# A change to a kernel

A Trainium2 kernel in raw Bass. Each change is traced through the code before it is run; then its result is given, and at the end why.

## The inputs

From the reference program:

~~~python
D_MODEL = 2048
BATCH = 1
SEQ = 512
DEPTH = 1
DEC_BATCH = 8
DEC_SEQ = 4
PAST_LEN = 4096
PAGE_SIZE = 128
D_MIX = D_MODEL
D_GLA = D_MIX // 2
GLA_HEADS = 4
GLA_DK = D_GLA // 2 // GLA_HEADS
GLA_DV = D_GLA // GLA_HEADS
GLA_RANK = 16
GLA_TAU = 16.0
GLA_CHUNK = 64
D_CONV = D_MIX // 4
CONV_W = 3
D_CM = D_MIX // 4
CM_HEADS = 4
CM_HD = D_CM // CM_HEADS
CM_CHUNK = 128
D_FF = ((8 * D_MODEL + 3 * 256 - 1) // (3 * 256)) * 256
EPS = 1e-6
IN_SIZES = (GLA_HEADS * GLA_DK, GLA_HEADS * GLA_DK, D_GLA, D_GLA, GLA_RANK,
            D_CONV, D_CONV, D_CONV, D_CM, D_CM)
D_IN = sum(IN_SIZES)
kernel_name = "hybrid_gla_shortconv_chunkmlp_step"
_drawn_inputs = setup_inputs
def setup_inputs(seed: int = 0) -> dict:
    key = jax.random.key(seed)
    ks = jax.random.split(key, 24)
    nrm = lambda k, s: jax.random.normal(k, s, dtype=jnp.float32)
    return {
        "x_prompt": nrm(ks[0], (BATCH, SEQ, D_MODEL)),
        "x_sample": nrm(ks[1], (DEC_BATCH, DEC_SEQ, D_MODEL)),
        "state_gla": nrm(ks[2], (DEPTH, DEC_BATCH, GLA_HEADS, GLA_DK, GLA_DV)),
        "state_conv": nrm(ks[3], (DEPTH, DEC_BATCH, CONV_W - 1, D_CONV)),
        "norm1_g": 1.0 + 0.05 * nrm(ks[4], (DEPTH, D_MODEL)),
        "w_in": nrm(ks[5], (DEPTH, D_MODEL, D_IN)) * D_MODEL ** -0.5,
        "w_a2": nrm(ks[6], (DEPTH, GLA_RANK, GLA_HEADS * GLA_DK)) * GLA_RANK ** -0.5,
        "b_a": 0.1 * nrm(ks[7], (DEPTH, GLA_HEADS * GLA_DK)),
        "gla_g": 1.0 + 0.05 * nrm(ks[8], (DEPTH, D_GLA)),
        "conv_w": nrm(ks[9], (DEPTH, CONV_W, D_CONV)) * CONV_W ** -0.5,
        "conv_b": 0.01 * nrm(ks[10], (DEPTH, D_CONV)),
        "cm_ln_g": 1.0 + 0.05 * nrm(ks[11], (DEPTH, D_CM)),
        "cm_ln_b": 0.01 * nrm(ks[12], (DEPTH, D_CM)),
        "cm_ws": 0.1 * nrm(ks[13], (DEPTH, CM_HEADS, CM_CHUNK, CM_CHUNK)),
        "cm_bs": 1.0 + 0.1 * nrm(ks[14], (DEPTH, CM_HEADS, CM_CHUNK)),
        "w_out": nrm(ks[15], (DEPTH, D_MIX, D_MODEL)) * D_MIX ** -0.5,
        "norm2_g": 1.0 + 0.05 * nrm(ks[16], (DEPTH, D_MODEL)),
        "w_gate": nrm(ks[17], (DEPTH, D_MODEL, D_FF)) * D_MODEL ** -0.5,
        "w_up": nrm(ks[18], (DEPTH, D_MODEL, D_FF)) * D_MODEL ** -0.5,
        "w_down": nrm(ks[19], (DEPTH, D_FF, D_MODEL)) * D_FF ** -0.5,
        "final_g": 1.0 + 0.05 * nrm(ks[20], (D_MODEL,)),
    }
def setup_inputs(seed=0):
    import zlib
    import numpy as np
    out = dict(_drawn_inputs(seed))
    spreads = {}
    factors = {'gla_g': 3.239, 'conv_b': 8.0, 'cm_ln_b': 5.759, 'cm_bs': 3.194, 'norm2_g': 2.826}
    for name, (base, spread) in spreads.items():
        noise = np.random.default_rng([zlib.crc32(name.encode()), seed]).standard_normal(out[name].shape)
        drawn = base * np.exp(spread * noise) if base else spread * noise
        out[name] = __import__('jax').numpy.asarray(drawn.astype(out[name].dtype))
    for name, factor in factors.items():
        out[name] = (out[name] * factor).astype(out[name].dtype)
    return out
~~~

## The kernel

This version passes the check below. Parts that the changes do not touch are left out, as marked.

~~~python
from contextlib import ExitStack
import concourse.bass as bass
from concourse import mybir
F32 = mybir.dt.float32
F32R = mybir.dt.float32r
I32 = mybir.dt.int32
ALU = mybir.AluOpType
ACT = mybir.ActivationFunctionType
P = 128
D = 2048
KT = D // P
TP = 512
DB, DS = 8, 4
TS = DB * DS
T = TP + TS
QB = P + DS
TH = T // 2
HEADS, DK, DV, RANK = 4, 128, 256, 16
CHUNK = 64
# ... lines 20 to 24 left out
T_Q, T_K, T_CV, T_CU, T_V, T_CONV, T_R, N_IN = 1, 5, 9, 13, 17, 25, 37, 45
HK = KT // 2
CH = HK * P
# ... lines 28 to 39 stand in the diff
C11, C22, C12, C21 = range(4)
PARTS = ((0, 0), (1, 1), (0, 1), (1, 0))
T_OF = (0, 3, 1, 2)
T_LAST = HK - 1
MIX_ORDER = list(range(HK, KT)) + list(range(HK))
# ... lines 45 to 55 left out
BLOCKS = tuple((a * TH + at, skip, w) for a in range(2)
# ... lines 57 to 61 left out
A_KINDS = ("var1", "z", "b", "mu", "var_cm", "vvt", "p", "s", "on")
V_KINDS = A_KINDS + ("kdt", "zc", "vt", "qs")
def mixer_plan():
# ... lines 65 to 70 left out
    order = [piece for c in sorted(plan) for piece in plan[c]]
    return plan, order
class Count:
    def __init__(self):
        self.n = 0
# ... lines 76 to 82 stand in the diff
            return ctx.enter_context(nc.sbuf_tensor(name, shape, dt))
        def sem(name):
            return ctx.enter_context(nc.semaphore(name))
# ... lines 86 to 93 left out
        w_hi = sb("w_hi", [P, RING, CH], F32R)
        w_lo = sb("w_lo", [P, RING, CH], F32R)
# ... lines 96 to 102 left out
        with ExitStack() as late:
            sg_hi = late.enter_context(nc.sbuf_tensor("sg_hi", [P, 3, HK, TH], F32R))
            sg_lo = late.enter_context(nc.sbuf_tensor("sg_lo", [P, 3, HK, TH], F32R))
            hst = late.enter_context(nc.sbuf_tensor("hst", [P, 4, T], F32))
            w_22 = late.enter_context(nc.sbuf_tensor("w_22", [P, CH], F32))
            w_12 = late.enter_context(nc.sbuf_tensor("w_12", [P, CH], F32))
            w_s = late.enter_context(nc.sbuf_tensor("w_s", [P, CH], F32))
        with ExitStack() as states:
# ... lines 111 to 116 stand in the diff
        vs4 = sb("vs4", [P, HEADS * DV], F32R)
        kd4 = sb("kd4", [P, HEADS * DK], F32R)
        S = sb("S", [P, HEADS, DV])
        with nc.sbuf_tensor("alw", [P, KT, P], F32R) as alw:
# ... lines 121 to 139 left out
        mxf = mix[:].rearrange("p k t -> p (k t)")
# ... lines 141 to 155 left out
        acc = [ctx.enter_context(nc.psum_tensor(f"acc{i}", [P, 2, 512], F32)) for i in range(2)]
        g01 = ctx.enter_context(nc.psum_tensor("g01", [P, 2, 512], F32))
        g23 = ctx.enter_context(nc.psum_tensor("g23", [P, 2, 512], F32))
        g = [g01[:, 0, :], g01[:, 1, :], g23[:, 0, :], g23[:, 1, :]]
        w_11, w_21 = w_raw[:, 0, :], w_raw[:, 1, :]
        pa, pb, pc, pd = acc[1], acc[0], g01, g23
        opf_hi, opf_lo = (o[:].rearrange("p k t -> p (k t)").rearrange("p (f k t) -> p f k t", f=4, k=HK)
                          for o in (op_hi, op_lo))
        xg = trf.rearrange("p (i b t) -> p i b t", i=HK, b=4)
        hid = tmp[:].rearrange("p a t -> p (a t)").rearrange("p (b t) -> p b t", b=4)
# ... lines 166 to 169 left out
        w_t = hsf[:, 4 * TH:4 * TH + CH]
# ... lines 171 to 176 stand in the diff
            return acc[t % 2][:, :, 0:TH]
# ... lines 178 to 183 left out
        w_landed = [sem(f"w_landed{i}") for i in range(RAW)]
        hi_ready = sem("hi_ready")
        lo_ready = sem("lo_ready")
# ... lines 187 to 189 left out
        op_h = sem("op_h")
        op_rdy = sem("op_rdy")
        sq_done = sem("sq_done")
        sq_add = sem("sq_add")
        chunk_done = sem("chunk_done")
        acc_free = sem("acc_free")
        inter = sem("inter")
        post_v = sem("post_v")
# ... lines 198 to 210 left out
        mix_done = sem("mix_done")
        s0_split_h = sem("s0_split_h")
        s0_split = sem("s0_split")
# ... lines 214 to 219 stand in the diff
        std_done = sem("std_done")
        rstd_ok = sem("rstd_ok")
        h_out = sem("h_out")
        h_in = [sem(f"h_in{i}") for i in range(BATCHES)]
# ... lines 224 to 228 left out
        t_rdy = sem("t_rdy")
# ... lines 230 to 256 left out
        stored = sem("stored")
        plan, order = mixer_plan()
        def number(piece):
            return order.index(piece) + 1
# ... lines 261 to 271 stand in the diff
            return PAIRS_H[(s - FT) // BATCHES]
        def block_of(s, idx):
            return (w_11, w_s[:], w_s[:], w_12[:], w_11 if s <= FT else w_t, w_s[:], w_22[:])[idx]
# ... lines 275 to 278 left out
        def _(sp):
            def load(slot, src, c, cols=CH):
                if not isinstance(c, int) or c >= 4:
                    sp.wait_ge(hi_ready, c - 3)
                    sp.wait_ge(lo_ready, c - 3)
                sp.dma_start(w_raw[:, slot % RAW, 0:cols], src).then_inc(w_landed[slot % RAW], 16)
# ... lines 285 to 292 left out
            for i in range(2, 8):
                load_x(i)
                if i in (3, 5):
                    load(4 + i // 4, w_in[2 + i // 4], 4 + i // 4)
            for dst, src in ((idn[:], ident), (triu[:], tri), (mA[:], maskA), (mS[2 * TS:], maskS), (bm[:], bmask),
# ... lines 298 to 303 stand in the diff
                sp.wait_ge(post_v, parts(V_KINDS, ("s", i + 2)))
                sp.dma_start(s0_dram(gla_s, i), S0[:, i % 2, :]).then_inc(s0_out[i % 2], 16)
            def load_s0(i, again=0):
                if again and i >= 2:
                    sp.wait_ge(s0_out[i % 2], 16 * (i // 2))
# ... lines 309 to 314 left out
            for c in range(6, C_OUT):
# ... lines 316 to 325 left out
                if c == S_AT[-1] + 8:
                    sp.wait_ge(post_v, parts(V_KINDS, ("p", PAIRS - 1)))
                    sp.dma_start(gla_p.rearrange("h d e -> d h e"), S[:]).then_inc(stored, 16)
                    sp.wait_ge(inter, number(("s", 9)))
# ... lines 330 to 335 stand in the diff
                elif pairs_of(s) == 4:
                    src = w_d4[4 * (s - FT - 2 * BATCHES) + j]
                else:
                    src = w_d3[4 * (s - FT) + j]
                if s == 0:
                    if j < 2:
                        sp.wait_ge(hi_ready, C_ST - 3 + j)
                        sp.wait_ge(lo_ready, C_ST - 3 + j)
# ... lines 344 to 347 left out
                else:
                    sp.wait_ge(lo_ready, split(NP * (s - 1) + 4 + j))
                sp.dma_start((w_11, w_21, w_22[:], w_12[:])[j][:, 0:columns(s)], src).then_inc(blk_in[j], 16)
            def spill_h(i):
                sp.wait_ge(acc_free, N_IN + 2 * i + 2)
                sp.dma_start(h_dram[:, 2 * i:2 * i + 2, :], hst[:, 2 * (i % 2):2 * (i % 2) + 2, :]).then_inc(h_out, 16)
            def spill_hidden(j):
                sp.wait_ge(hf_rdy, j + 1)
                for d, t in zip(hf_dram, (hf_hi, hf_lo)):
                    sp.dma_start(d.rearrange("f p j t -> p f j t")[:, :, j, :], t[:].bitcast(F32)).then_inc(hf_out, 16)
            def load_form(c, p):
                j, h, e = PAIR_AT[c], PAIRS_H[c], 4 * (c % 2)
                for d, t in zip(hf_dram, (form_hi, form_lo)):
                    sp.dma_start(t[p][:, e:e + h, :].bitcast(F32), d[HID_FORM[p], :, j:j + h, :])\
# ... lines 362 to 377 stand in the diff
            sp.wait_ge(mix_done, 8)
            sp.dma_start(conv_o, cst[:]).then_inc(stored, 16)
            for s in range(1, FT):
# ... lines 381 to 387 stand in the diff
                if s % 2 == 0 and s >= 4:
# ... lines 389 to 391 left out
            sp.wait_ge(hf_out, 32 * PAIRS_H[0])
# ... lines 393 to 458 left out
        def _(act):
            own, took = Count(), Count()
            def chain(ins):
                ins.then_inc(a_own, 1)
                act.wait_ge(a_own, own.up())
# ... lines 464 to 467 left out
            def split_hi(c, slot):
                act.wait_ge(w_landed[slot % RAW], landed(c, slot))
                if not isinstance(c, int) or c >= 6:
                    act.wait_ge(chunk_done, c - 3)
                nc.scalar.copy(w_hi[:, slot % RING, :], w_raw[:, slot % RAW, :]).then_inc(hi_ready, 1)
# ... lines 473 to 560 left out
            def evac(t):
                if T_CV <= t < T_V:
                    j = t - T_CV
                    take()
                    m = mix[:, 12 + j if t < T_CU else 4 + j, :]
                    nc.scalar.activation(m, m, ACT.Gelu).then_inc(gelu_done, 1)
# ... lines 567 to 581 stand in the diff
                if c % 2 and c > 5:
                    evac(c // 2)
# ... lines 584 to 586 left out
                if c == OSQ_AT:
                    act.wait_ge(post_v, parts(V_KINDS, ("s", 9)))
                    act.wait_ge(post_v, parts(V_KINDS, ("p", PAIRS - 1)))
                    out_squares(0)
# ... lines 591 to 599 stand in the diff
                nc.scalar.activation(tmp[:, n % 2, :], src, ACT.Square).then_inc(hsq_done, 1)
# ... lines 601 to 608 stand in the diff
                nc.scalar.copy(sg_hi[:, 1:3, i, :], xg[:, i, 2:4, :]).then_inc(sg_h, 1)
            def last_single_hi(i):
                act.wait_ge(xg_done, KT - 1 + i)
                b = slice(0, 1) if i == 0 else slice(1, 3)
# ... lines 613 to 619 stand in the diff
                return slice(s % 2, s % 2 + 1) if s < FT else slice(0, 2)
            def bank_read(s, piece):
                act.wait_ge(c_read, 4 * s + piece + (1 if s < FT else 5))
            def to_sbuf(out, bank, s, ready):
                nc.scalar.copy(out[:, sides(s)], bank[:, sides(s), 0:TH]).then_inc(ready, 1)
            def seed_d(s):
                bank_read(s, C21)
                nc.scalar.copy(pd[:, sides(s), 0:TH], pb[:, sides(s), 0:TH]).then_inc(seeded_d, 1)
# ... lines 628 to 667 left out
            def finish_part(i):
# ... lines 669 to 674 left out
                act.wait_ge(part_sq, i + 1)
# ... lines 676 to 701 stand in the diff
            form_t_hi(2, 0, HK, 3 * HK + 1)
# ... lines 703 to 746 left out
        def _(pe):
# ... lines 748 to 755 left out
            def chunk(c, slot, t, par, ks, start, stop, rhs_hi=op_hi, rhs_lo=op_lo, ready=None):
                pe.wait_ge(hi_ready, c - 1)
                pe.wait_ge(lo_ready, c - 1)
                if start and not isinstance(t, int) or start and t > 2:
                    pe.wait_ge(acc_free, t - 1)
                for j, k in enumerate(ks):
                    if ready is not None:
                        ready(k)
                    last = products(par, slot, j, k, start and j == 0, stop and j == len(ks) - 1, rhs_hi, rhs_lo)
                last.then_inc(chunk_done, 1)
# ... lines 766 to 801 left out
            def piece(kind, i):
# ... lines 803 to 903 left out
                last.then_inc(inter, 1)
            for c in range(3, C_OUT):
                if c > 3:
                    t, half = c // 2, c % 2
# ... lines 908 to 925 stand in the diff
                pe.wait_ge(lo_ready, c - 1)
                fresh = idx < 2
                for q in sides:
                    out = banks[idx][:, q, 0:TH]
                    at = (q * h if len(sides) > 1 else 0)
                    for j in range(h):
                        if ready is not None:
                            ready(j)
                        w_h = w_hi[:, slot, (at + j) * P:(at + j + 1) * P]
# ... lines 935 to 941 left out
            def quad(c, n, s, first=False, second=False):
                side = (n // NP) % 2
                for idx in range(NP):
# ... lines 945 to 948 left out
                            def ready(j):
                                if j == 0:
                                    pe.wait_ge(sg_rdy, T_LAST)
                                if j == T_LAST:
                                    pe.wait_ge(sg_rdy, T_LAST + 1)
# ... lines 954 to 963 left out
# ... lines 964 to 982 stand in the diff
                        nc.tensor.matmul(pd[:, 0, 0:TH], w_hi[:, C_ST % RING, 0:P], form_hi[0][:, 0, :], start=True,
                                         stop=True, skip_group_check=True)
# ... lines 985 to 1041 left out
        def _(dve):
            own, took = Count(), Count()
            def chain(ins):
                ins.then_inc(v_own, 1)
                dve.wait_ge(v_own, own.up())
            def take():
                dve.wait_ge(a_to_v, took.up())
            def f32(ap):
                return ap.bitcast(F32)
            def split_lo(c, slot):
                dve.wait_ge(hi_ready, c - 1)
                nc.vector.tensor_tensor(w_lo[:, slot % RING, :], w_raw[:, slot % RAW, :],
                                        f32(w_hi[:, slot % RING, :]), ALU.subtract).then_inc(lo_ready, 1)
# ... lines 1055 to 1307 left out
            def evac(t):
# ... lines 1309 to 1324 left out
                elif t < T_R:
# ... lines 1326 to 1333 left out
                    if part == 2:
                        nc.vector.tensor_tensor(mix[:, 8 + i, :], mix[:, 8 + i, :], tmp[:, 0, :], ALU.mult)\
                            .then_inc(mix_done, 1)
                else:
                    i = t - T_R
                    normalised(two(tmp[:, i % 2, :]), acc[t % 2])
                    dve.wait_ge(acc_free, t + 1)
                    dve.nop().then_inc(v_to_a, 1)
# ... lines 1342 to 1358 stand in the diff
                for kind, i in plan.get(c, ()):
                    if kind in V_KINDS:
                        post(kind, i)
                if c == OSQ_AT:
                    out_square_sum(0)
# ... lines 1364 to 1372 stand in the diff
                    dve.wait_ge(h_out, 8 * m - 16)
                nc.vector.tensor_tensor(two(hst[:, m % 4, :]), acc[(N_IN + m) % 2][:, :, 0:TH], two(trunk[:, m, :]),
                                        ALU.add).then_inc(acc_free, 1)
            def add_square(n):
                before = n + 1 if n < KT else n + 2
                dve.wait_ge(hsq_done, n + 1)
                dve.wait_ge(hsq_add, before)
                nc.vector.tensor_tensor(rstd[:], rstd[:], tmp[:, n % 2, :], ALU.add).then_inc(hsq_add, 1)
# ... lines 1381 to 1386 left out
            def forms(i):
                dve.wait_ge(xg_done, 2 * i + 2)
                dve.wait_ge(sg_h, i + 1)
                nc.vector.tensor_tensor(sg_lo[:, 0, i, :], xg[:, i, 0, :], f32(sg_hi[:, 0, i, :]), ALU.subtract)
                nc.vector.tensor_tensor(sg_lo[:, 1:3, i, :], xg[:, i, 2:4, :], f32(sg_hi[:, 1:3, i, :]), ALU.subtract)\
                    .then_inc(sg_rdy, 1)
                dve.wait_ge(sg_rdy, i + 1)
                differences(xg[:, i], t_made, 3 * i)
# ... lines 1395 to 1406 left out
            def form_t_lo(f, at, end, n):
                dve.wait_ge(t_hi, n)
                nc.vector.tensor_tensor(opf_lo[:, f, at:end], xg[:, at:end, T_OF[f], :], f32(opf_hi[:, f, at:end]),
                                        ALU.subtract).then_inc(t_rdy, 1)
# ... lines 1411 to 1510 left out
            def hidden_t_lo(q):
                dve.wait_ge(ht_hi, q // 2 + 1)
                nc.vector.tensor_tensor(hf_lo[:, 3:7, :], hid, f32(hf_hi[:, 3:7, :]), ALU.subtract).then_inc(hf_rdy, 1)
            dve.wait_ge(acc_free, N_IN)
            nc.vector.memset(rstd[:], 0.0).then_inc(hsq_add, 1)
            dve.wait_ge(x_back, 16 * 4)
# ... lines 1517 to 1537 stand in the diff
                    split_lo(c + 4, c + 4)
                else:
                    if c + 4 == C_ST:
                        sum_block(0, 0)
                    block_lo(0, c + 4 - C_ST)
# ... lines 1543 to 1568 stand in the diff
            sum_block(1, 1)
# ... lines 1570 to 1642 left out
            scale(1, pb, range(0, 4, 2))
            diagonal(0, 2)
# ... lines 1645 to 1651 stand in the diff
def kernel(**inputs):
    import numpy as np
# ... lines 1654 to 1658 left out
    def tiles(w):
        k, m = w.shape
        return w.reshape(2, k // P // 2, P, m // P, P).transpose(3, 0, 2, 1, 4).reshape(m // P * 2, P, -1)
    x = np.concatenate([a["x_prompt"].reshape(TP, D), a["x_sample"].reshape(TS, D)])
    w = a["w_in"][0]
    parts, at = [], 0
# ... lines 1665 to 1670 left out
    wo = a["w_out"][0].reshape(KT, P, D)[MIX_ORDER].reshape(D, D)
    def blocks(w):
        k, m = w.shape
        return w.reshape(k // (2 * P), 2, P, m // P, P).transpose(3, 1, 2, 0, 4).reshape(m // P * 2, P, -1)
# ... lines 1675 to 1682 stand in the diff
            (("norm1_g", D), ("norm2_g", D), ("final_g", D), ("gla_g", HEADS * DV), ("conv_w", 512), ("conv_b", 512),
             ("cm_ln_g", 512), ("cm_ln_b", 512)) for j in range(a[n].size // size)]
    ws = a["cm_ws"][0]
    wsbd = np.zeros((TS, 4, TS), ws.dtype)
# ... lines 1687 to 1689 left out
    tri = ((s <= t) & (s // CHUNK == t // CHUNK)) / 16.0
    tri_s = ((s <= t) & (s // DS == t // DS))[:, :TS] / 16.0
    arrays = {
# ... lines 1693 to 1702 stand in the diff
        "wsbd": wsbd,
        "bs": a["cm_bs"][0].reshape(4 * P),
# ... lines 1705 to 1708 left out
        "maskA": np.tile(s % CHUNK <= t[:, :CHUNK], (1, HEADS)).astype(np.int32),
        "maskS": np.tile(((s <= t) & (s // DS == t // DS))[:TS, :TS], (1, HEADS)).astype(np.int32),
# ... lines 1711 to 1725 left out
~~~

## The check

Each version is built for the chip and then run in the instruction-level simulator with its race detector on. The run must end, and the outputs must be finite and agree with the reference within bounds. A version can fail by a data race, a semaphore race, a deadlock, NaN or inf, wrong values, a read of memory that it has not written, or a refusal by the build. The simulator fills memory that was never written with NaN and refuses most reads of bytes that still belong to an earlier tile.

## Change 1, to the kernel above

~~~diff
--- before.py
+++ after.py
@@ -28,12 +28,14 @@
 RING = 4
 RAW = 2
 C_OUT = 2 * N_IN
-C_ST = C_OUT + 2 * KT
 NP = 7
+HP = HK // 2
 PAIRS_H = (3, 3, 4, 4, 4, 4)
 PAIR_AT = tuple(sum(PAIRS_H[:c]) for c in range(len(PAIRS_H)))
 NCH = len(PAIRS_H)
 BATCHES = KT // 4
+C_B = C_OUT + NP * BATCHES
+C_ST = C_B + KT
 NS = FT + NCH * BATCHES
 HID_FORM = (0, 3, 6, 1, 4, 2, 5)
 TAIL = NS - BATCHES
@@ -76,7 +78,7 @@
     def up(self):
         self.n += 1
         return self.n
-def build(nc, xT, w_alr, w_in, w_out, w_gu, w_d4, w_d3, vecs, wa2, wm, wsbd, bs, s0, cbuf, ident, tri, maskA, maskS,
+def build(nc, xT, w_alr, w_in, w_oa, w_out, w_gu, w_d4, w_d3, vecs, wa2, wm, wsbd, bs, s0, cbuf, ident, tri, maskA, maskS,
           bmask, yT, gla_p, gla_s, conv_o, cmv):
     with ExitStack() as ctx:
         def sb(name, shape, dt=F32):
@@ -111,6 +113,10 @@
             s0_hi = states.enter_context(nc.sbuf_tensor("s0_hi", [P, 2, 4 * DV], F32R))
             s0_lo = states.enter_context(nc.sbuf_tensor("s0_lo", [P, 2, 4 * DV], F32R))
             qm = states.enter_context(nc.sbuf_tensor("qm", [P, DB * QB + TS], F32R))
+        with ExitStack() as late:
+            late.enter_context(nc.sbuf_tensor("mix_head", [P, KT, T], F32))
+            fa_hi = late.enter_context(nc.sbuf_tensor("fa_hi", [P, 3, HP, TH], F32R))
+            fa_lo = late.enter_context(nc.sbuf_tensor("fa_lo", [P, 3, HP, TH], F32R))
         mix = sb("mix", [P, KT, T])
         kd = sb("kd", [P, 4, HEADS * DK])
         ov = sb("ov", [3 * TS, HEADS * DV])
@@ -171,6 +177,11 @@
         sq4 = [b.rearrange("p (q t) -> p q t", q=2) for b in (tmp[:, 0, :], tmp[:, 1, :], gate, up)]
         form_hi = (sg_hi[:, 0], opf_hi[:, 0], opf_hi[:, 1], sg_hi[:, 1], opf_hi[:, 2], sg_hi[:, 2], opf_hi[:, 3])
         form_lo = (sg_lo[:, 0], opf_lo[:, 0], opf_lo[:, 1], sg_lo[:, 1], opf_lo[:, 2], sg_lo[:, 2], opf_lo[:, 3])
+        mg = mxf[:, HK * T:].rearrange("p (i b t) -> p i b t", i=HP, b=4)
+        ta_hi, ta_lo = ([o[:, f // 2, HP * (f % 2):HP * (f % 2) + HP] for f in range(4)] for o in (opf_hi, opf_lo))
+        mixform_hi = (fa_hi[:, 0], ta_hi[0], ta_hi[1], fa_hi[:, 1], ta_hi[2], fa_hi[:, 2], ta_hi[3])
+        mixform_lo = (fa_lo[:, 0], ta_lo[0], ta_lo[1], fa_lo[:, 1], ta_lo[2], fa_lo[:, 2], ta_lo[3])
+        aside = hid.rearrange("p (q r) t -> p q r t", q=2)
         h_dram = nc.dram_tensor("h_dram", (P, KT, T), F32).ap()
         hf_dram = [nc.dram_tensor(f"hf_dram{i}", (NP, P, FT // 2, TH), F32).ap() for i in range(2)]
         def accv(t):
@@ -214,6 +225,18 @@
         s0_in = [sem(f"s0_in{i}") for i in range(2)]
         s0_out = [sem(f"s0_out{i}") for i in range(2)]
         x_back = sem("x_back")
+        blk_a_in = [sem(f"blk_a_in{i}") for i in range(4)]
+        fa_h = sem("fa_h")
+        fa_rdy = sem("fa_rdy")
+        ta_made = sem("ta_made")
+        ta_h = sem("ta_h")
+        ta_rdy = sem("ta_rdy")
+        sa_made = sem("sa_made")
+        seeded_a = sem("seeded_a")
+        p5_aside = sem("p5_aside")
+        u1_aside = sem("u1_aside")
+        seeded_da = sem("seeded_da")
+        ca_read = sem("ca_read")
         hsq_done = sem("hsq_done")
         hsq_add = sem("hsq_add")
         var_done = sem("var_done")
@@ -261,11 +284,17 @@
         def parts(kinds, piece):
             return sum(p[0] in kinds for p in order[:number(piece)])
         def landed(c, slot):
-            return c * 8 - 8 * (slot % RAW)
+            return (c if c < C_OUT else c - NP * BATCHES) * 8 - 8 * (slot % RAW)
         def done(n):
             return C_ST + n + 1
         def split(n):
             return C_ST + n - 1
+        def done_a(n):
+            return C_OUT + n + 1
+        def split_a(n):
+            return C_OUT + n - 1
+        def block_a(idx):
+            return (w_11, w_s[:], w_s[:], w_12[:], w_11, w_s[:], w_22[:])[idx]
         def rows(b):
             return trunk[:, 4 * b:4 * b + 4, :].rearrange("p (q r) (t c) -> p q r t c", r=2, t=2)
         def pairs_of(s):
@@ -298,6 +327,18 @@
                              (wa2s, wa2), (wmm, wm), (wsb[:], wsbd), (bsb, bs.partition_broadcast(P)),
                              (cbs[:], cbuf)):
                 sp.dma_start(dst, src).then_inc(mid_in, 16)
+            def load_mix_block(s, j):
+                if s == 0:
+                    if j < 2:
+                        sp.wait_ge(hi_ready, C_OUT - 3 + j)
+                        sp.wait_ge(lo_ready, C_OUT - 3 + j)
+                elif j % 2:
+                    sp.wait_ge(sa_made, 4 * s - 1 + j // 2)
+                    if s == 1 and j == 3:
+                        sp.wait_ge(lo_ready, split_a(3))
+                else:
+                    sp.wait_ge(lo_ready, split_a(NP * (s - 1) + 4 + j))
+                sp.dma_start((w_11, w_21, w_22[:], w_12[:])[j], w_oa[4 * s + j]).then_inc(blk_a_in[j], 16)
             def s0_dram(t, i):
                 return t[i // 2, i % 2]
             def store_s0(i):
@@ -330,6 +371,12 @@
                     for i in range(4):
                         sp.dma_start(trunk[:, 4 * i:4 * i + 4, :], xT[:, 4 * i:4 * i + 4, :]).then_inc(x_back, 16)
                 load(c, w_in[c - 2], c)
+                if c == C_OUT - 4:
+                    sp.wait_ge(stored, 16)
+                    for i in range(2):
+                        sp.wait_ge(s0_out[i], 16 * 4)
+                if c in (C_OUT - 3, C_OUT - 2):
+                    load_mix_block(0, c - C_OUT + 5)
             def load_block(s, j):
                 if s < FT:
                     src = w_gu[4 * s + j]
@@ -362,16 +409,19 @@
                         .then_inc(form_in[p], 16)
             def load_h(b):
                 sp.dma_start(trunk[:, 4 * b:4 * b + 4, :], h_dram[:, 4 * b:4 * b + 4, :]).then_inc(h_in[b], 16)
-            sp.wait_ge(stored, 16)
-            for i in range(2):
-                sp.wait_ge(s0_out[i], 16 * 4)
-            for c in range(C_OUT, C_ST):
-                load(c, w_out[c - C_OUT], c)
-                if c >= C_OUT + 10 and (c - C_OUT - 10) % 4 == 0:
-                    spill_h((c - C_OUT - 10) // 4)
+            load_mix_block(0, 0)
+            load_mix_block(0, 1)
+            for s in range(1, BATCHES):
+                for j in (1, 3, 0, 2):
+                    load_mix_block(s, j)
+            for c in range(C_B, C_ST):
+                load(c, w_out[c - C_B], c)
+                if c >= C_B + 7 and (c - C_B - 7) % 2 == 0:
+                    spill_h((c - C_B - 7) // 2)
                 if c in (C_ST - 4, C_ST - 3):
                     load_block(0, c - C_ST + 6)
             load_block(0, 0)
+            spill_h(5)
             load_block(0, 1)
             spill_h(6)
             spill_h(7)
@@ -381,7 +431,7 @@
                 for j in (1, 3, 0, 2):
                     load_block(s, j)
                 if s == 2:
-                    sp.wait_ge(t_rdy, 5)
+                    sp.wait_ge(t_rdy, 9)
                     sp.wait_ge(h_out, 16 * HK)
                     load_h(0)
                     load_h(1)
@@ -567,15 +617,59 @@
                 elif t >= T_R:
                     silu(t - T_R)
             def op_hi_tile(k):
-                act.wait_ge(mix_done, 8 if k < 8 else k + 1)
+                act.wait_ge(mix_done, k + 1)
+                act.wait_ge(chunk_done, C_OUT)
                 nc.scalar.copy(op_hi[:, k, :], mix[:, MIX_ORDER[k], :]).then_inc(op_h, 1)
+            def mix_single_hi():
+                act.wait_ge(mix_done, 8)
+                act.wait_ge(post_v, parts(V_KINDS, order[-1]))
+                act.wait_ge(inter, number(order[-1]))
+                act.wait_ge(stored, 16)
+                for i in range(2):
+                    act.wait_ge(s0_out[i], 16 * 4)
+                nc.scalar.copy(fa_hi[:, 0], mg[:, :, 0, :])
+                nc.scalar.copy(fa_hi[:, 1:3], mg[:, :, 2:4, :].rearrange("p i b t -> p b i t")).then_inc(fa_h, 1)
+            def mix_t_hi(f):
+                act.wait_ge(chunk_done, C_OUT - 1)
+                act.wait_ge(ta_made, 3)
+                nc.scalar.copy(ta_hi[f], mg[:, :, T_OF[f], :]).then_inc(ta_h, 1)
+            def seed_da(s):
+                nc.scalar.copy(pd[:, :, 0:TH], pb[:, :, 0:TH]).then_inc(seeded_da, 1)
+            def mix_block_hi(s, idx):
+                n = NP * s + idx
+                act.wait_ge(chunk_done, done_a(n - 4))
+                if idx == 1 and s >= 1:
+                    act.wait_ge(ca_read, 4 * (s - 1))
+                    seed_da(s - 1)
+                if idx == 4:
+                    act.wait_ge(acc_free, N_IN)
+                    if s:
+                        act.wait_ge(ca_read, 4 * (s - 1) + C22 + 1)
+                    nc.scalar.copy(pb[:, :, 0:TH], pa[:, :, 0:TH]).then_inc(seeded_a, 1)
+                if idx == 5:
+                    if s:
+                        act.wait_ge(ca_read, 4 * (s - 1) + C12 + 1)
+                    else:
+                        act.wait_ge(mix_done, KT)
+                    nc.scalar.copy(aside[:, :, 1, :], pc[:, :, 0:TH]).then_inc(p5_aside, 1)
+                if idx == 6:
+                    nc.scalar.copy(aside[:, :, 0, :], pb[:, :, 0:TH]).then_inc(u1_aside, 1)
+                if idx in (0, 3, 6):
+                    act.wait_ge(blk_a_in[(0, 0, 0, 3, 0, 0, 2)[idx]], 16 * (s + 1))
+                else:
+                    act.wait_ge(sa_made, 4 * s + (0, 1, 2, 0, 3, 4, 0)[idx])
+                nc.scalar.copy(w_hi[:, (C_OUT + n) % RING, :], block_a(idx)).then_inc(hi_ready, 1)
             for c in range(3, C_OUT):
                 act.wait_ge(chunk_done, c + 1)
-                if c == C_OUT - 1:
-                    evac(c // 2)
-                    for k in range(HK, KT):
-                        op_hi_tile(k)
-                    split_hi(c + 4, c + 4)
+                if c >= C_OUT - 4:
+                    if c % 2:
+                        evac(c // 2)
+                    mix_block_hi(0, c + 4 - C_OUT)
+                    if c == C_OUT - 4:
+                        mix_single_hi()
+                    if c == C_OUT - 2:
+                        for f in range(4):
+                            mix_t_hi(f)
                     continue
                 if c == 5:
                     early(qT[:, 1, :], accv(2))
@@ -591,9 +685,6 @@
                 split_hi(c + 4, c + 4)
                 if c + 2 in QS_AT:
                     split_s0_hi(QS_AT.index(c + 2))
-                if c == C_OUT - 2:
-                    for k in range(HK):
-                        op_hi_tile(k)
             def square(src, n):
                 if n >= 2:
                     act.wait_ge(hsq_add, n if n < KT else n + 1)
@@ -601,8 +692,6 @@
             def residual_out(m):
                 act.wait_ge(acc_free, N_IN + m + 1)
                 nc.scalar.mul(trunk[:, m, :], hst[:, m % 4, :], vec[:, V_G2 + m:V_G2 + m + 1]).then_inc(xg_done, 1)
-                if m < KT - 2:
-                    square(hst[:, m % 4, :], m)
             def single_hi(i):
                 act.wait_ge(xg_done, 2 * i + 2)
                 nc.scalar.copy(sg_hi[:, 0, i, :], xg[:, i, 0, :])
@@ -613,7 +702,7 @@
                 t = slice(0, 1) if i == 0 else slice(2, 4)
                 nc.scalar.copy(sg_hi[:, b, T_LAST, :], xg[:, T_LAST, t, :]).then_inc(sg_h, 1)
             def form_t_hi(f, at, end, made):
-                act.wait_ge(chunk_done, C_ST - 1 if f < 2 else C_ST)
+                act.wait_ge(chunk_done, C_B if f < 2 else C_ST)
                 act.wait_ge(t_made, made)
                 nc.scalar.copy(opf_hi[:, f, at:end], xg[:, at:end, T_OF[f], :]).then_inc(t_hi, 1)
             def sides(s):
@@ -676,26 +765,45 @@
                 for q in range(2):
                     m = KT - 4 + 2 * q + r
                     nc.scalar.mul(y[:, q, :], y[:, q, :], vec[:, V_GF + m:V_GF + m + 1]).then_inc(y_scaled, 1)
+            for s in range(BATCHES):
+                for idx in range(NP):
+                    if s or idx >= 4:
+                        mix_block_hi(s, idx)
+                    if s == 1:
+                        op_hi_tile(HK + idx)
+                    if s == 2 and idx == 0:
+                        op_hi_tile(KT - 1)
             load_tables(ACT.Sqrt)
-            for c in range(C_OUT, C_ST):
+            split_hi(C_B, C_B)
+            act.wait_ge(chunk_done, done_a(NP * BATCHES - 3))
+            act.wait_ge(ca_read, 4 * (BATCHES - 1))
+            seed_da(BATCHES - 1)
+            for c in range(C_B + 1, C_B + 4):
+                act.wait_ge(chunk_done, c - 3)
+                split_hi(c, c)
+            for c in range(C_B, C_ST):
                 act.wait_ge(chunk_done, c + 1)
-                i, s = divmod(c - C_OUT, 4)
-                if c == C_ST - 2:
-                    form_t_hi(0, 0, HK, 3 * T_LAST + 1)
-                if s % 2:
-                    residual_out(2 * i + s // 2)
-                if c in (C_ST - 3, C_ST - 1):
-                    last_single_hi(int(c == C_ST - 1))
+                m = c - C_B
+                residual_out(m)
+                if m >= KT - 2:
+                    last_single_hi(m - KT + 2)
                 if c + 4 < C_ST:
                     split_hi(c + 4, c + 4)
                 else:
                     block_hi(0, c + 4 - C_ST)
-                if s == 0 and i:
-                    single_hi(i - 1)
-                if c == C_ST - 3:
-                    square(hst[:, 2, :], KT - 2)
-                if c == C_ST - 2:
-                    form_t_hi(1, 0, T_LAST, 3 * T_LAST)
+                if m < KT - 1:
+                    square(hst[:, m % 4, :], m)
+                if m % 2 and m < KT - 2:
+                    single_hi(m // 2)
+                if m == 10:
+                    form_t_hi(0, 0, 4, 3 * 4)
+                    form_t_hi(1, 0, 4, 3 * 4)
+                if m == 13:
+                    form_t_hi(0, 4, 6, 3 * 6)
+                    form_t_hi(1, 4, 6, 3 * 6)
+                if m == KT - 2:
+                    form_t_hi(1, 6, T_LAST, 3 * T_LAST)
+                    form_t_hi(0, 6, HK, 3 * T_LAST + 1)
             form_t_hi(1, T_LAST, HK, 3 * T_LAST + 3)
             block_hi(0, 4)
             square(hst[:, 3, :], KT - 1)
@@ -908,18 +1016,51 @@
                     chunk(c, c, t, t, range(HK * half, HK * (half + 1)), half == 0, half == 1)
                 for kind, i in plan.get(c, ()):
                     piece(kind, i)
-            def op_ready(base):
-                def ready(k):
-                    if k % 2 == 0:
-                        pe.wait_ge(op_rdy, base + k + 2)
-                return ready
-            with pe.Fori(0, KT // 2) as i:
+            banks = (pa, pc, pb, pa, pb, pc, pd)
+            def mix_product(s, idx):
+                n = NP * s + idx
+                slot = (C_OUT + n) % RING
+                pe.wait_ge(hi_ready, C_OUT + n - 1)
+                pe.wait_ge(lo_ready, C_OUT + n - 1)
+                for q in range(2):
+                    out = banks[idx][:, q, 0:TH]
+                    for j in range(HP):
+                        at = (q * HP + j) * P
+                        w_h, w_l = w_hi[:, slot, at:at + P], w_lo[:, slot, at:at + P]
+                        x_h, x_l = mixform_hi[idx][:, j, :], mixform_lo[idx][:, j, :]
+                        for i, (w, x) in enumerate(((w_h, x_h), (w_h, x_l), (w_l, x_h))):
+                            last = nc.tensor.matmul(out, w, x, start=idx < 2 and j == 0 and i == 0,
+                                                    stop=j == HP - 1 and i == 2, skip_group_check=True)
+                last.then_inc(chunk_done, 1)
+            pe.wait_ge(fa_rdy, 1)
+            for s in range(BATCHES):
+                for idx in range(NP):
+                    if idx == 0 and s == 0:
+                        pe.wait_ge(acc_free, N_IN - 1)
+                        pe.wait_ge(hi_ready, C_OUT - 1)
+                        for q in range(2):
+                            nc.tensor.matmul(pd[:, q, 0:TH], w_hi[:, C_OUT % RING, 0:P], mixform_hi[0][:, 0, :],
+                                             start=True, stop=True, skip_group_check=True)
+                    elif idx == 0:
+                        pe.wait_ge(ca_read, 4 * (s - 1) + C11 + 1)
+                    elif idx == 1 and s:
+                        pe.wait_ge(ca_read, 4 * (s - 1) + C12 + 1)
+                    elif idx == 2:
+                        pe.wait_ge(seeded_a, s + 1)
+                    elif idx == 4:
+                        pe.wait_ge(u1_aside, s + 1)
+                    elif idx == 5:
+                        pe.wait_ge(p5_aside, s + 1)
+                    elif idx == 6:
+                        pe.wait_ge(seeded_da, s + 1)
+                    if s == 0 and idx in (1, 2, 4, 6):
+                        pe.wait_ge(ta_rdy, (1, 2, 4, 6).index(idx) + 1)
+                    mix_product(s, idx)
+            pe.wait_ge(op_rdy, KT + HK)
+            with pe.Fori(0, KT // 4) as i:
                 for s in range(4):
-                    half = s % 2
-                    chunk(i * 4 + (C_OUT + s), C_OUT + s, i * 2 + (N_IN + s // 2), N_IN + s // 2,
-                          range(HK * half, HK * (half + 1)), half == 0, half == 1,
-                          ready=op_ready(KT) if s < 2 else None)
-            banks = (pa, pc, pb, pa, pb, pc, pd)
+                    pe.wait_ge(ca_read, 4 * (BATCHES - 1) + (C11, C22)[s % 2] + 1)
+                    chunk(i * 4 + (C_B + s), C_B + s, i * 4 + (N_IN + s), N_IN + s, range(HK, KT), True, True)
             def product(c, n, sides, h, e=0, ready=None):
                 slot, idx = (C_ST + n) % RING, n % NP
                 pe.wait_ge(hi_ready, c - 1)
@@ -964,19 +1105,17 @@
                     if second and idx == 1:
                         pe.wait_ge(std_done, 1)
                     if first and idx == 1:
-                        pe.wait_ge(t_rdy, 1)
+                        pe.wait_ge(t_rdy, 6)
                     if first and idx == 2:
                         def ready(j):
-                            if j == 0:
-                                pe.wait_ge(t_rdy, 2)
                             if j == T_LAST:
-                                pe.wait_ge(t_rdy, 3)
+                                pe.wait_ge(t_rdy, 7)
                     if first and idx in (3, 5):
                         pe.wait_ge(sg_rdy, T_LAST + 2)
                     if first and idx == 4:
-                        pe.wait_ge(t_rdy, 4)
+                        pe.wait_ge(t_rdy, 8)
                     if first and idx == 6:
-                        pe.wait_ge(t_rdy, 5)
+                        pe.wait_ge(t_rdy, 9)
                     if first and idx == 0:
                         pe.wait_ge(hi_ready, C_ST - 1)
                         pe.wait_ge(sg_rdy, 1)
@@ -1342,17 +1481,85 @@
                     dve.wait_ge(silu_r, i + 1)
                     nc.vector.tensor_tensor(mix[:, i, :], mix[:, i, :], tmp[:, i % 2, :], ALU.mult)\
                         .then_inc(mix_done, 1)
+            def mix_block_lo(s, idx):
+                n = NP * s + idx
+                slot = (C_OUT + n) % RING
+                dve.wait_ge(hi_ready, split_a(n))
+                nc.vector.tensor_tensor(w_lo[:, slot, :], block_a(idx), f32(w_hi[:, slot, :]), ALU.subtract)\
+                    .then_inc(lo_ready, 1)
+            def mix_sum(s, i):
+                if i == 0:
+                    dve.wait_ge(blk_a_in[1], 16 * (s + 1))
+                    dve.wait_ge(blk_a_in[2], 16 * (s + 1))
+                    if s:
+                        dve.wait_ge(lo_ready, split_a(NP * s - 2))
+                    out, x, y, op = w_s, w_21, w_22, ALU.add
+                elif i == 1:
+                    dve.wait_ge(lo_ready, split_a(NP * s + 1))
+                    out, x, y, op = w_s, w_s, w_11, ALU.subtract
+                elif i == 2:
+                    out, x, y, op = w_11, w_11, w_21, ALU.subtract
+                else:
+                    dve.wait_ge(blk_a_in[3], 16 * (s + 1))
+                    dve.wait_ge(lo_ready, split_a(NP * s + 2))
+                    out, x, y, op = w_s, w_12, w_s, ALU.subtract
+                nc.vector.tensor_tensor(out[:, :], x[:, :], y[:, :], op).then_inc(sa_made, 1)
+            def mix_forms():
+                dve.wait_ge(fa_h, 1)
+                nc.vector.tensor_tensor(fa_lo[:, 0], mg[:, :, 0, :], f32(fa_hi[:, 0]), ALU.subtract)
+                for b in (1, 2):
+                    last = nc.vector.tensor_tensor(fa_lo[:, b], mg[:, :, b + 1, :], f32(fa_hi[:, b]), ALU.subtract)
+                last.then_inc(fa_rdy, 1)
+                dve.wait_ge(fa_rdy, 1)
+                nc.vector.tensor_tensor(mg[:, :, 0:2, :], mg[:, :, 1::2, :], mg[:, :, 0:2, :], ALU.subtract)\
+                    .then_inc(ta_made, 1)
+                dve.wait_ge(ta_made, 1)
+                nc.vector.tensor_tensor(mg[:, :, 3, :], mg[:, :, 3, :], mg[:, :, 0, :], ALU.subtract).then_inc(ta_made, 1)
+                dve.wait_ge(ta_made, 2)
+                nc.vector.tensor_tensor(mg[:, :, 2, :], mg[:, :, 2, :], mg[:, :, 3, :], ALU.subtract).then_inc(ta_made, 1)
+            def mix_t_lo(f):
+                dve.wait_ge(ta_h, f + 1)
+                nc.vector.tensor_tensor(ta_lo[f], mg[:, :, T_OF[f], :], f32(ta_hi[f]), ALU.subtract).then_inc(ta_rdy, 1)
+            def mix_outputs(s, piece):
+                y = rows(s)
+                dve.wait_ge(chunk_done, done_a(NP * s + (3, 4, 5, 6)[piece]))
+                if piece == C11:
+                    out, bank = y[:, :, 0, 0, :], pa
+                elif piece == C22:
+                    dve.wait_ge(seeded_da, s + 1)
+                    out, bank = y[:, :, 1, 1, :], pb
+                elif piece == C12:
+                    out, bank = y[:, :, 0, 1, :], pc
+                else:
+                    out, bank = y[:, :, 1, 0, :], pd
+                nc.vector.tensor_tensor(out, out, bank[:, :, 0:TH], ALU.add).then_inc(ca_read, 1)
+            def mix_summands(s):
+                y = rows(s)
+                dve.wait_ge(ca_read, 4 * s + C22 + 1)
+                dve.wait_ge(u1_aside, s + 1)
+                dve.wait_ge(p5_aside, s + 1)
+                chain(nc.vector.tensor_tensor(y[:, :, :, 1, :], y[:, :, :, 1, :], aside, ALU.add))
             def op_lo_tile(k):
-                dve.wait_ge(op_h, KT + k + 1)
+                dve.wait_ge(op_h, HK + k + 1)
                 nc.vector.tensor_tensor(op_lo[:, k, :], mix[:, MIX_ORDER[k], :], f32(op_hi[:, k, :]), ALU.subtract)\
                     .then_inc(op_rdy, 1)
             for c in range(3, C_OUT):
                 dve.wait_ge(chunk_done, c + 1)
-                if c == C_OUT - 1:
-                    evac(c // 2)
-                    for k in range(HK, KT):
-                        op_lo_tile(k)
-                    split_lo(c + 4, c + 4)
+                if c >= C_OUT - 4:
+                    if c % 2:
+                        evac(c // 2)
+                    if c == C_OUT - 4:
+                        mix_sum(0, 0)
+                    mix_block_lo(0, c + 4 - C_OUT)
+                    if c == C_OUT - 4:
+                        mix_forms()
+                    if c == C_OUT - 3:
+                        mix_sum(0, 1)
+                        mix_sum(0, 2)
+                    if c == C_OUT - 2:
+                        mix_sum(0, 3)
+                        for f in range(4):
+                            mix_t_lo(f)
                     continue
                 if c % 2 and c > 5:
                     evac(c // 2)
@@ -1364,9 +1571,6 @@
                 split_lo(c + 4, c + 4)
                 if c + 2 in QS_AT:
                     split_s0_lo(QS_AT.index(c + 2))
-                if c == C_OUT - 2:
-                    for k in range(HK):
-                        op_lo_tile(k)
             def residual(m):
                 dve.wait_ge(acc_free, N_IN + m)
                 if m % 2 == 0 and m >= 4:
@@ -1517,21 +1721,51 @@
             dve.wait_ge(stored, 16)
             for i in range(2):
                 dve.wait_ge(s0_out[i], 16 * 4)
-            for c in range(C_OUT, C_ST):
+            for s in range(BATCHES):
+                for idx in range(NP):
+                    if idx == 0 and s:
+                        mix_outputs(s - 1, C11)
+                    if idx == 1 and s:
+                        mix_outputs(s - 1, C12)
+                    if idx == 2 and s:
+                        mix_outputs(s - 1, C21)
+                    if s or idx >= 4:
+                        mix_block_lo(s, idx)
+                    if idx == 0 and s:
+                        mix_outputs(s - 1, C22)
+                        mix_sum(s, 0)
+                        mix_summands(s - 1)
+                    if idx == 1 and s:
+                        mix_sum(s, 1)
+                        mix_sum(s, 2)
+                    if idx == 3 and s:
+                        mix_sum(s, 3)
+                    if s == 1:
+                        op_lo_tile(HK + idx)
+                    if s == 2 and idx == 0:
+                        op_lo_tile(KT - 1)
+            last = BATCHES - 1
+            split_lo(C_B, C_B)
+            mix_outputs(last, C11)
+            split_lo(C_B + 1, C_B + 1)
+            mix_outputs(last, C22)
+            mix_summands(last)
+            split_lo(C_B + 2, C_B + 2)
+            mix_outputs(last, C12)
+            split_lo(C_B + 3, C_B + 3)
+            mix_outputs(last, C21)
+            dve.wait_ge(ca_read, 4 * BATCHES)
+            for c in range(C_B, C_ST):
                 dve.wait_ge(chunk_done, c + 1)
-                i, s = divmod(c - C_OUT, 4)
-                m = 2 * i + s // 2
-                if c == C_ST - 2:
-                    form_t_lo(0, 0, HK, 1)
-                if s % 2:
-                    residual(m)
-                if m == KT - 2 and s % 2:
+                m = c - C_B
+                residual(m)
+                if m == KT - 2:
                     dve.wait_ge(acc_free, N_IN + KT - 1)
                     dve.nop().then_inc(c_read, 1)
-                if c == C_ST - 1:
+                if m == KT - 1:
                     break
-                if c == C_ST - 3:
-                    forms(i - 1)
+                if m == KT - 2:
+                    forms(m // 2 - 1)
                     last_single_lo(0)
                     last_difference(0, 1, 0, 1)
                 if c + 4 < C_ST:
@@ -1543,26 +1777,35 @@
                     if c + 4 == C_ST + 1:
                         sum_block(0, 1)
                         sum_block(0, 2)
-                if s == 1 and i and c < C_ST - 3:
-                    forms(i - 1)
-                if s % 2 == 0 and m:
+                if m:
                     add_square(m - 1)
+                if m % 2 == 0 and 0 < m < KT - 2:
+                    forms(m // 2 - 1)
+                if m == 10:
+                    form_t_lo(0, 0, 4, 1)
+                    form_t_lo(1, 0, 4, 2)
+                if m == 13:
+                    form_t_lo(0, 4, 6, 3)
+                    form_t_lo(1, 4, 6, 4)
+                if m == KT - 2:
+                    form_t_lo(1, 6, T_LAST, 5)
+                    form_t_lo(0, 6, HK, 6)
             dve.wait_ge(acc_free, N_IN + KT)
             dve.nop().then_inc(c_read, 7)
-            form_t_lo(1, 0, T_LAST, 2)
             last_single_lo(1)
             last_difference(1, 3, 1, 2)
             last_difference(3, 3, 0, 3)
             last_difference(2, 2, 3, 4)
-            form_t_lo(1, T_LAST, HK, 3)
+            form_t_lo(1, T_LAST, HK, 7)
             block_lo(0, 3)
             block_lo(0, 4)
             sum_block(0, 3)
-            form_t_lo(2, 0, HK, 4)
+            form_t_lo(2, 0, HK, 8)
             block_lo(0, 5)
+            add_square(KT - 2)
             add_square(KT - 1)
             block_lo(0, 6)
-            form_t_lo(3, 0, HK, 5)
+            form_t_lo(3, 0, HK, 9)
             block_lo(1, 0)
             sum_block(1, 0)
             block_lo(1, 1)
@@ -1645,7 +1888,7 @@
             scale(1, pb, range(4, NV_OUT, 2))
             dve.wait_ge(factor_psum, 3)
             scale(0, pc, range(0, NV_OUT, 2))
-INS = ("xT", "w_alr", "w_in", "w_out", "w_gu", "w_d4", "w_d3", "vecs", "wa2", "wm", "wsbd", "bs", "s0", "cbuf",
+INS = ("xT", "w_alr", "w_in", "w_oa", "w_out", "w_gu", "w_d4", "w_d3", "vecs", "wa2", "wm", "wsbd", "bs", "s0", "cbuf",
        "ident", "tri", "maskA", "maskS", "bmask")
 OUTS = (("yT", (P, KT, T)), ("gla_p", (HEADS, DK, DV)), ("gla_s", (HEADS, 2, P, 4 * DV)),
         ("conv_o", (P, 4, 2 + 2 * DB)), ("cmv", (P, 4, TS)))
@@ -1675,8 +1918,7 @@
     gu = np.stack([a["w_gate"][0].reshape(D, FT, P), a["w_up"][0].reshape(D, FT, P)], axis=2).reshape(D, 2 * DFF)
     wgu = blocks(gu)[np.arange(4 * FT).reshape(FT, 4)[:, [0, 2, 3, 1]].reshape(-1)]
     wd = a["w_down"][0].reshape(FT // 2, 2, P, BATCHES, 2, 2, P)
-    def down_blocks(c):
-        part = wd[PAIR_AT[c]:PAIR_AT[c] + PAIRS_H[c]]
+    def down_blocks(part):
         y = np.stack([part[:, k, :, :, :, r, :] for r, k in ((0, 0), (1, 0), (1, 1), (0, 1))])
         return y.transpose(3, 0, 2, 4, 1, 5).reshape(4 * BATCHES, P, -1)
     cols = [feature_major(a[n].reshape(-1, size))[:, :, j] for n, size in
@@ -1693,10 +1935,11 @@
         "xT": feature_major(x),
         "w_alr": wal.reshape(KT, P, RANK).transpose(1, 0, 2),
         "w_in": win,
-        "w_out": tiles(wo),
+        "w_oa": down_blocks(wo[:D // 2].reshape(HP, 2, P, BATCHES, 2, 2, P)),
+        "w_out": tiles(wo)[1::2],
         "w_gu": wgu,
-        "w_d4": np.concatenate([down_blocks(c) for c in range(2, NCH)]),
-        "w_d3": np.concatenate([down_blocks(c) for c in range(2)]),
+        "w_d4": np.concatenate([down_blocks(wd[PAIR_AT[c]:PAIR_AT[c] + PAIRS_H[c]]) for c in range(2, NCH)]),
+        "w_d3": np.concatenate([down_blocks(wd[PAIR_AT[c]:PAIR_AT[c] + PAIRS_H[c]]) for c in range(2)]),
         "vecs": np.concatenate(cols, axis=1),
         "wa2": np.concatenate([a["w_a2"][0], a["w_a2"][0], a["b_a"][:1]]),
         "wm": ws.transpose(2, 0, 1).reshape(P, 4 * P),
~~~

### Trace

1. Hunks, in order. Constants: KT=16, HK=8, HP=4, CH=1024, T=544, TH=272, C_OUT=90, BATCHES=4, C_B=118, C_ST=134 (was 122).
- `build` gains `w_oa`.
- New `mix_head`, `fa_hi`, `fa_lo` in a closed ExitStack, before `mix`.
- Views `mg` (mix tiles 8..15), `ta_hi/ta_lo` (opf forms 0, 1), `aside` (tmp).
- Twelve new semaphores; `landed` shifted by 28; `done_a`, `split_a`, `block_a`.
- SP: `load_mix_block`, `stored`/`s0_out` waits moved to c=86, new load and spill loop, `t_rdy` 9.
- ACT: `mix_single_hi`, `mix_t_hi`, `seed_da`, `mix_block_hi`; `square` moved; `form_t_hi` waits `C_B`.
- PE: `mix_product` on pa, pc, pb, pd; Fori of 4 trips; `t_rdy` renumbered.
- DVE: `mix_block_lo`, `mix_sum`, `mix_forms`, `mix_t_lo`, `mix_outputs`, `mix_summands`; `op_h` wait; new main loop.
- Host: `w_oa`, `w_out` odd halves.

2. Counters. `split_hi(c)` waits `chunk_done` c-3 for its ring slot and PE waits `hi_ready` c-1, so split c raises `hi_ready` to c-1 and chunk c raises `chunk_done` to c+1. `done_a(n)`=91+n and `split_a(n)`=89+n fit. `landed(118,118)`=720: loads 2..89 put 44 on slot 0 (704), load 118 makes 720. `landed(119,119)`=91·8-8=720 likewise. Consistent.

3. Space. `mix_head` is 34816 B, `fa_hi` plus `fa_lo` 26112 B, 60928 B together. The earlier `late` group takes 2·26112+8704+3·4096=73216 B. The new group lies inside that extent and begins at or past the end of `mix`, over `kd`, `ov`, `vs4`, `kd4`, `S` and the start of `S0`. It spans about 34816..60928, so it overlaps `sg_lo` and `hst` (52224..60928) and stays below `w_22` at 60928. No growth.

4. Are the aliased `fa` bytes free when written? `mix_single_hi` waits `post_v` and `inter` for `order[-1]`, `stored` 16, `s0_out` 64. The SP lines that issue the last s0 stores are left out. The next writer, `residual(0)` into `hst`, waits `chunk_done` 119, after every mix product. `single_hi(0)` into `sg_hi` (mix tiles 0..11) follows all `op_lo_tile` reads through `op_rdy` and `chunk_done`. Closed on the printed lines.

5. `w_22`, `w_12`, `w_s` are first written after SP's waits at c=86 and `load(86)`, which needs `hi_ready` 83. Blocks j=2, 3 go out at c=87, 88; j=0 waits 87 (split 88 read slot 0), j=1 waits 88 (split 89 read slot 1). ACT at c=86 waits `blk_a_in[0]`; load 88 needs `hi_ready` 85, load 89 needs 86, both raised at c=82, 83. `mix_sum(0,0)` needs `blk_a_in[1]`, that is `lo_ready` 88, raised at c=85. No cycle.

6. Weight sums, s=0. `mix_sum(0,1)` waits `lo_ready` 90 (lo of n=1, ordered after `sa_made` 1 through `hi_ready`). `mix_sum(0,2)` writes `w_11` with no wait directly after `mix_sum(0,1)` read it: a write after a read on one engine. The Trainium skill page "PSUM — Partial Sum Buffer" gives the Vector queue as strict FIFO; "VectorE: DVE Perf Modes" names read after write as unsafe and does not speak of write after read. No operand of sum 2 is written by sum 1, and the lo read of `w_11` (89) is covered by the wait at 90. `mix_sum(0,3)` waits 91. For s=1, j=1 waits `sa_made` 3, j=3 waits 4 and `lo_ready` 92, j=0 waits 93, j=2 waits 95. For s=2, j=3 waits `sa_made` 8, itself after `lo_ready` 98; lo of n=10 (99) precedes `mix_sum(1,3)` only in DVE order, while ACT's hi read of n=10 is covered, since lo n=10 waited `hi_ready` 99 earlier on that queue. The load for s=2, j=3 holds by FIFO completion.

7. `load(118)` into `w_11` waits `hi_ready`/`lo_ready` 115 = n=26, after n=25 (idx 4, last read of `w_11`). `load(119)` waits 116, after `mix_sum(3,2)`.

8. `ta` writes. `mix_t_hi` waits `chunk_done` 89, yet chunk 89 is still reading op tiles 8..15. `ta` covers opf forms 0, 1: 2·8·272=4352 elements, tiles 0..7 exactly, last read by chunk 88 (89). `op_hi_tile(8..15)` waits 90. Later `form_t_hi` f<2 waits 118 = `done_a(27)`; Fori chunks read only tiles 8..15. No overlap.

9. `op_rdy`/`op_h`. Old DVE wait KT+k+1, new HK+k+1: k=8 gives 17, matching a base of 16. PE waits 24=16+8. Agreed.

10. `mix_done` 8 for `mg` (tiles 8..15) matches the old `8 if k < 8` with MIX_ORDER. The later `conv_o` wait is unaffected.

11. PSUM, s=0. n=0 writes pa=acc[1] after `acc_free` 44 (t=43 evacuated). `seeded_a` copy sits in `mix_block_hi(0,4)`: waits `chunk_done` 91 and `acc_free` 45, copies pa to pb; n=2 waits it; n=3 adds onto pa after n=2, so after the copy. Does n=1 need ACT's block 4? No: hi 1 came at c=87. `p5_aside` waits 92, `u1_aside` 93; n=4 waits `u1_aside`, n=5 `p5_aside`. `seed_da(0)` in block (1,1) waits `done_a(4)`=95; n=6 waits it, and hi of n=6 was earlier. DVE's C22 read of pb waits `seeded_da`, so ACT and DVE never share pb. Written bits of pb: set by t=44's chunks over the same columns, never cleared. pd bits: set by the dummy `start=True` matmuls, one per bank. pc and pa restart at idx<2.

12. `aside` and tmp. `aside` is hid index q·2+r. The r=1 write at s=0 waits `mix_done` 16; r=0 follows on ACT. For s≥1 the write waits `ca_read` 4(s-1)+3; with DVE order C11, C22, summands (chained), C12, C21 that count follows the chain wait. PE idx 1 waits the same 3 for the pc read. `seed_da(s)` waits 4s for the pd read. Summands and C12 both update y[..0,1]; the chain orders them. `square(0)` into tmp follows `acc_free` 46, after the final summands. Cycle test at s=1: C22 waits `seeded_da` 1; ACT needs hi n=7 (`done_a(3)`, `blk_a_in[0]`←lo 93), then seeds before waiting `sa_made` 5. C12 needs n=5, C21 needs n=6; both reachable. Lo n=9 follows C21, ACT hi n=9 needs `sa_made` 6, issued at idx 1. Clear.

13. Tail. Fori s=0 writes acc[1] after `ca_read` 13, s=1 acc[0] after 14; `acc_free` t-1 holds. `seed_da(3)` waits `done_a(25)`=116; split 118 needs chunk 114 only. `dve.wait_ge(ca_read, 16)` precedes `residual`.

14. Main loop. `spill_h(0)` at c=125 (needs `acc_free` 47); `residual(4)` needs `h_out` 16 and `chunk_done` 123. Load 125 needs hi 122, split 123 at ACT m=1. Spill 1 at c=127 after hi 124 (m=3), needed by residual 6. Spill 4 at c=133, hi 130 (m=9), needed at m=12. `spill_h(5)` follows `load_block(0,0)` (hi 131, m=10), needed at m=14; ACT m=12 waits the block. `load_block(0,1)` follows spill 5 (`acc_free` 57, m=11). No cycle. `square(m)` reads `hst` slot m%4; does residual(m+4) wait? It needs chunk 122+m+… whose split precedes the square; but `add_square(m)` at DVE m+1 waits `hsq_done` m+1. Closed. `square(15)` waits `hsq_add` 15 (n=13), reached before `break`.

15. `t_made`: `forms(3)` at m=8 gives 12, `forms(5)` at m=12 gives 18, m=14 gives 21, 22. `t_hi` order 1..6 matches `form_t_lo`; PE's 6..9 match. At m=14 DVE runs `block_lo(0,2)` before the form los, ACT `block_hi(0,2)` before the form his.

16. Weighing. No certain fault appeared. The riskiest accesses are the `fa` writes over mixer state, closed by the waits in `mix_single_hi`, and ACT's seeding of pb, closed by `acc_free` N_IN. Residual risk lies in unseen lines (late g-bank users, block waits) and the host layout of `w_oa`. The forecast is a pass.

Verdict before the run: it passes the check (chance of passing: 62 in 100).

### Result

The version failed with a semaphore race.

~~~text
SemaphoreRace: DVE (I-17461) waits for semaphore $167 h_out >= 16, which can be met by SP (I-450) (incremented it to 16) and also by SP (I-458) (incremented it to 32): on hardware the wait may pass after either.
~~~

## Trying a fix

DVE's wait for `h_out` 16 is the one `residual(4)` makes. `spill_h(0)` (I-450) raises the count to 16 and `spill_h(1)` (I-458) to 32. `spill_h(1)` waits only for `acc_free` 49, which `residual(3)` supplies, so it is not ordered after the wait. The change set the spills two loads apart, at c=125 and c=127; they were four apart. `load(127)` needs `hi_ready` 124, from split 125, whose data was issued before `spill_h(0)`. Nothing therefore shows that the first spill has finished. Later pairs repeat this, up to `spill_h(6)` against the wait for 96 in `residual(14)`. Each spill needs the earlier ones' increments before it starts, or to be ordered after the wait that counts them. A wait inside `spill_h` orders every call, wherever the loads stand.

~~~diff
--- before.py
+++ after.py
@@ -397,4 +397,6 @@
                 sp.dma_start((w_11, w_21, w_22[:], w_12[:])[j][:, 0:columns(s)], src).then_inc(blk_in[j], 16)
             def spill_h(i):
+                if i:
+                    sp.wait_ge(h_out, 16 * i)
                 sp.wait_ge(acc_free, N_IN + 2 * i + 2)
                 sp.dma_start(h_dram[:, 2 * i:2 * i + 2, :], hst[:, 2 * (i % 2):2 * (i % 2) + 2, :]).then_inc(h_out, 16)
~~~

`spill_h(i)` now begins only after exactly `16 * i` has arrived, so its increment follows every increment that an earlier DVE wait counted. SP's own new waits are safe, since the next spill follows them in SP order. The total stays 128. No cycle arises, because an issued spill needs nothing further to finish. The remaining risk is a second race hidden behind this one, in the new block or form hand-offs or in left-out lines, or wrong values. Chance of passing: 72 in 100.

The patched version passed the check.

The pass confirms that the unordered spills caused the message; the patched version was not run on a chip. The wait in `spill_h` cures the fault for every intermediate count. It gives up overlap between consecutive spills and holds SP's later loads behind each wait. For i = 7 it adds order that no printed wait needs: DVE's last intermediate wait is for 96, and SP then waits for the full 128.

## Why change 1 failed

A wait for at least a count is safe if a further increment is ordered after the wait or after the increments that it counted. The Trainium skill page "DMA: Bandwidth & Descriptors" gives the danger: with two DMAs on one semaphore, the later one's early engine completions can fill the count.

On a chip `residual(4)` could overwrite `hst` while spill 0 still reads it (not run).

Before the change, spill 1 (c=104) followed load 104's wait for split 102. The data of that split was loaded after spill 0 (c=100) was issued and had landed. On each SDMA engine that load's semaphore increment lands only after every earlier write from that engine, spill 0's increment included.

The trace in hindsight. Step 14 held the numbers: "`residual(4)` needs `h_out` 16" and "Spill 1 at c=127 after hi 124 (m=3), needed by residual 6". It closed with "No cycle", testing only whether each wait can be met. It assumed that `h_out` 16 means spill 0 has finished, though its own "m=3" lets spill 1 issue before the wait at m=4. All of this is printed, so step 16 was wrong to place the residual risk in unseen lines and the host layout of `w_oa`.

Step 1's "Twelve new semaphores" are twelve names but fifteen semaphores. Step 3's offsets assume an allocator layout that is not printed. The patched version needed no second repair.

To carry over. When a change tightens the spacing of DMAs that share one semaphore, check for each intermediate wait value that the next DMA is ordered after that wait or after the earlier DMA is known complete. Showing that the wait can be met is not enough.
